# A change to a kernel

A Trainium2 kernel in raw Bass. Each change is traced through the code before it is run; then its result is given, and at the end why.

## The inputs

From the reference program:

~~~python
D_MODEL = 1024
BATCH = 1
SEQ = 256
DEPTH = 2
DEC_BATCH = 1
DEC_SEQ = 64
PAST_LEN = 512
CHUNK = 64
QBLOCK = 128
HEAD_DIM = 64
GROUP_WIDTH = D_MODEL // 4
N_GH = GROUP_WIDTH // HEAD_DIM
RMS_EPS = 1e-6
ROPE_THETA = 10000.0
LRU_WIDTH = GROUP_WIDTH
LRU_BLOCKS = N_GH
LRU_BLOCK = LRU_WIDTH // LRU_BLOCKS
CONV_W = 4
LRU_C = 8.0
MLA_HEADS = N_GH
MLA_Q_RANK = GROUP_WIDTH
MLA_KV_RANK = GROUP_WIDTH // 2
MLA_NOPE = HEAD_DIM
MLA_ROPE = HEAD_DIM // 2
MLA_V = HEAD_DIM
RET_HEADS = N_GH
RET_DK = HEAD_DIM
RET_DV = HEAD_DIM
MLSTM_HEADS = N_GH
MLSTM_DK = HEAD_DIM
MLSTM_DV = HEAD_DIM
FFN_HIDDEN = -(-8 * D_MODEL // (3 * 256)) * 256
IN_SIZES = (LRU_WIDTH, LRU_WIDTH,
            MLA_Q_RANK, MLA_KV_RANK, MLA_ROPE,
            RET_HEADS * RET_DK, RET_HEADS * RET_DK, RET_HEADS * RET_DV, RET_HEADS * RET_DV,
            MLSTM_HEADS * MLSTM_DK, MLSTM_HEADS * MLSTM_DK, MLSTM_HEADS * MLSTM_DV, MLSTM_HEADS * MLSTM_DV,
            2 * MLSTM_HEADS)
~~~

The reference program's inputs, by name, type and shape:

~~~text
x_prompt: float32 [1, 256, 1024]
x_sample: float32 [1, 64, 1024]
cache_mla_ckv: float32 [2, 1, 512, 128]
cache_mla_krope: float32 [2, 1, 512, 32]
state_lru_h: float32 [2, 1, 256]
state_lru_conv: float32 [2, 1, 3, 256]
state_ret: float32 [2, 1, 4, 64, 64]
state_mlstm_C: float32 [2, 1, 4, 64, 64]
state_mlstm_n: float32 [2, 1, 4, 64]
state_mlstm_m: float32 [2, 1, 4]
norm_mix: float32 [2, 1024]
w_in: float32 [2, 1024, 2984]
lru_conv_w: float32 [2, 4, 256]
lru_conv_b: float32 [2, 256]
lru_wa: float32 [2, 4, 64, 64]
lru_ba: float32 [2, 256]
lru_wx: float32 [2, 4, 64, 64]
lru_bx: float32 [2, 256]
lru_lambda: float32 [2, 256]
mla_q_norm: float32 [2, 256]
mla_wq_b: float32 [2, 256, 384]
mla_qn_norm: float32 [2, 64]
mla_qr_norm: float32 [2, 32]
mla_kv_norm: float32 [2, 128]
mla_kr_norm: float32 [2, 32]
mla_wkv_b: float32 [2, 128, 512]
mla_kn_norm: float32 [2, 64]
mlstm_b_if: float32 [2, 8]
out_norm: float32 [2, 1024]
w_out: float32 [2, 1024, 1024]
norm_ffn: float32 [2, 1024]
w_gu: float32 [2, 1024, 5632]
w_down: float32 [2, 2816, 1024]
~~~

## The kernel

This version passes the check below. Parts that the changes do not touch are left out, as marked.

~~~python
from contextlib import ExitStack
import numpy as np
import concourse.bass as bass
from concourse import mybir
ALU = mybir.AluOpType
ACT = mybir.ActivationFunctionType
AX = mybir.AxisListType
F32 = mybir.dt.float32
P = 128
D = 1024
KT = D // P
SEQ, DEC, PAST = 256, 64, 512
DEPTH = 2
T = SEQ + DEC
TP = 384
NT = TP // P
G = 256
H, HD = 4, 64
ROPE = 32
QR = G
KVR = 128
QD = HD + ROPE
FFN = 2816
FT = FFN // P
CONV = 4
AW = SEQ + DEC + CONV - 1
# ... lines 27 to 32 left out
LG = [float(np.log(1.0 - 2.0 ** (-5.0 - h))) for h in range(H)]
GELU = 2.0 * float(np.sqrt(2.0 / np.pi))
LN_MIN = 2.0 ** -60
SIG_MIN = -43.0
C_LX, C_LG, C_QL, C_KV, C_RQ = 0, 256, 512, 768, 928
C_RK, C_RV, C_RG = C_RQ + G, C_RQ + 2 * G, C_RQ + 3 * G
C_MQ = C_RQ + 4 * G
# ... lines 40 to 45 stand in the diff
        nonlocal n
        full = np.zeros((P, a.shape[1]), np.float32)
        full[:a.shape[0]] = a
        at[name] = (n, a.shape[1])
        parts.append(full)
        n += a.shape[1]
    i = np.arange(P)
    put("ident", np.eye(P))
    put("ones", np.ones((P, P)))
    put("headmean", (i[:, None] // HD == i[None, :] // HD) / HD)
    put("swap", (i[:, None] == (i[None, :] ^ 32)))
    diff = np.full((P, 512), -1, np.int64)
    diff[:, 0:256] = np.arange(256)[None, :] - i[:, None]
    diff[:, 256:384] = np.arange(128)[None, :] - i[:, None]
    diff[:, 448:512] = np.arange(64)[None, :] - i[:, None]
    ok = diff >= 0
    put("negmask", np.where(ok, 0.0, NEG))
    lg = np.log(1.0 - 2.0 ** (-5.0 - np.arange(H)))
    put("decay", np.concatenate([np.where(ok, np.exp(np.where(ok, diff, 0) * lg[h]), 0.0) for h in range(H)], 1))
    row_head = lambda pair: 2 * pair + i // HD
    put("cross", np.concatenate([np.exp((np.arange(DEC)[None, :] + 1.0) * lg[row_head(p)][:, None])
                                 for p in range(2)], 1))
    pos = np.concatenate([np.arange(SEQ), PAST + np.arange(DEC), np.zeros(TP - T)]).astype(np.float32)
    inv = (np.float32(10000.0) ** (-np.arange(32, dtype=np.float32) / np.float32(32))).astype(np.float32)
    ang = (pos[None, :T] * inv[i % 32][:, None]).astype(np.float32)
    put("cos_f", np.cos(ang))
    put("sin_f", np.sin(ang) * np.where(i % 64 < 32, -1.0, 1.0)[:, None])
    inv = (np.float32(10000.0) ** (-np.arange(16, dtype=np.float32) / np.float32(16))).astype(np.float32)
    ang = (pos[:, None] * inv[None, :]).astype(np.float32).reshape(NT, P, 16).transpose(1, 0, 2)
    put("cos_t", np.concatenate([np.cos(ang), np.cos(ang)], 2).reshape(P, NT * 32))
    put("sin_t", np.sin(ang).reshape(P, NT * 16))
    put("headrow", np.repeat(np.eye(H), P, 1))
    put("pairrow", np.concatenate([(row_head(p)[None, :] == np.arange(H)[:, None]) for p in range(2)], 1))
    put("early", (i[None, :] < 64) * (i[:, None] == 0))
    put("late", np.where(i[:, None] == 0, NEG, 0.0) * np.ones((1, 64)))
    return np.concatenate(parts, 1).astype(np.float32), at
NCONST = constants()[0].shape[1]
# ... lines 83 to 91 left out
def layer_uses():
# ... lines 93 to 106 left out
    fill = [("rqs0", "rqs1", "rg0"), ("rg1", "rg2"), ("rks0", "rks1", "rv0"),
            ("rv1", "rv2", "rkt0", "rkt1")]
    for h in range(H):
        u += [(f"bk{h}", (4, 5)), (f"bq{h}", (6,)), (f"bs{h}", (2, 3))]
        for n in fill[h]:
# ... lines 112 to 116 left out
    fill = ["lx0", "lx1", "lg0", "lg1"]
    for h in range(H):
        u += [(f"cs{h}", (2 + h % 2,)), (f"co{h}", (4 + h % 2,))]
        d(fill[h])
    u += [("ga0", (6,)), ("gx0_", (7,)), ("ga1", (4,)), ("gx1_", (5,)), ("cT", (4, 5)),
          ("am0", (6,)), ("am1", (7,))]
# ... lines 123 to 130 stand in the diff
         ("mv", "w_in", C_MV, 256), ("mq", "w_in", C_MQ, 256), ("mk", "w_in", C_MK, 256),
         ("rq", "w_in", C_RQ, 256), ("rk", "w_in", C_RK, 256), ("rg", "w_in", C_RG, 256),
         ("rv", "w_in", C_RV, 256), ("lx", "w_in", C_LX, 256), ("lg", "w_in", C_LG, 256)]
    c += [(f"o{i}", "w_out", 256 * i, 256) for i in range(4)]
    c += [(f"f{j}", "w_gu", P * j, P) for j in range(FT)]
    c += [(f"y{q}_{r}", "w_down", 256 * q, r) for q in range(4) for r in range(3)]
    return c
CHUNKS = weight_chunks()
CHUNK_AT = {c[0]: i for i, c in enumerate(CHUNKS)}
NCH = len(CHUNKS)
# ... lines 141 to 148 stand in the diff
            return ctx.enter_context(nc.sbuf_tensor(name, shape, F32))
        sems = {}
        def sem(name):
            if name not in sems:
                sems[name] = ctx.enter_context(nc.semaphore(name))
            return sems[name]
        ring = sb("ring", [P, SLOTS, SLOT])
        cst = sb("cst", [P, NCONST])
        _, cat = constants()
# ... lines 158 to 161 left out
        xT = sb("xT", [P, KT, T])
        hT = sb("hT", [P, KT, TP])
        mixT = sb("mixT", [P, KT, T])
        sq = mixT
# ... lines 166 to 184 left out
        one_c = sb("one_c", [P, 1])
        AR = 10624
        arena = sb("arena", [P, AR])
        def view(base, n, **kw):
            assert base + n <= AR, (base, n)
# ... lines 190 to 197 stand in the diff
            b += n
            return view(b - n, n)
        ckvT = take(KTILES * P)
        vb = take(KTILES * G).rearrange("p (k h e) -> p k h e", k=KTILES, h=H)
# ... lines 202 to 208 left out
        qlT = view(bstart, 2 * TP).rearrange("p (k n) -> p k n", k=2)
        qls = view(bstart + 2 * TP, 2 * TP).rearrange("p (k n) -> p k n", k=2)
        qsq = view(bstart, NT * H * QD).rearrange("p (t h e) -> p t h e", t=NT, h=H)
        ksq = view(bstart + 1152, G).rearrange("p (h e) -> p h e", h=H)
        kT = view(bstart, KTILES * P)
        qT = view(bstart + 896, TP)
        pr = view(bstart + 1280, 1024)
        pT = view(bstart + 2304, 1024)
# ... lines 217 to 222 left out
        ay = take(2 * AW).rearrange("p (k n) -> p k n", k=2)
        aa = take(2 * AW).rearrange("p (k n) -> p k n", k=2)
        aw = take(2 * AW).rearrange("p (k n) -> p k n", k=2)
# ... lines 226 to 245 stand in the diff
        cin = dhf[:, 0:DEPTH * 256].rearrange("p (l k a d) -> p l k a d", l=DEPTH, k=2, a=2)
        yst = sb("yst", [P, 6, NT * H])
        sst = sb("sst", [HD + 1, 2, 2, HD])
        gif = raw[0:8, 0, :]
        gl8 = raw[0:8, 1:2, :]
        lfr = raw[0:H, 2, :]
        bro = raw[0:H, 3, :]
        mro = sb("mro", [H, T])
        r1 = sb("r1", [H, TP])
        r2 = sb("r2", [H, T])
        r3 = sb("r3", [H, DEC])
        nm = sb("nm", [H, TP])
        ctm = sb("ctm", [P, NT, H])
        em = sb("em", [P, NT, H])
        glb = sb("glb", [P, H + 2 * DEC])
# ... lines 261 to 265 left out
        banks = dict(uses)
        nfill = [sum(u[1][0] == k for u in uses) for k in range(8)]
        order = {}
        seen = [0] * 8
# ... lines 270 to 272 left out
        before = {}
# ... lines 274 to 280 left out
        def wait_filled(eng, use, l):
            k = banks[use][0]
            eng.wait_ge(filled[k], l * nfill[k] + order[use])
        def claim(pe, use, l):
            for prev in before[use]:
                if prev is not None:
                    k = banks[prev][0]
                    pe.wait_ge(read[k], l * nfill[k] + order[prev])
                elif l > 0:
                    for k in {banks[last[b_]][0] for b_ in banks[use]}:
                        pe.wait_ge(read[k], l * nfill[k])
                else:
                    pe.wait_ge(sem("x_turned"), KT)
                    pe.wait_ge(sem("cols_ready"), 1)
                    pe.wait_ge(sem("ct_ready"), 1)
        def bank(use, a, n, rows_=P):
            base = banks[use][0] * 512
            return flat[0:rows_, base + a:base + a + n]
        made = {}
        per = {}
        def need(eng, name, l, n, k=None):
            assert per.setdefault(name, n) == n, name
            eng.wait_ge(sem(name), l * n + (n if k is None else k))
        def stepper(eng, chain):
            def step(ins, name=None, bank_read=None):
                if bank_read is not None:
                    use, l = bank_read
                    k = banks[use][0]
                    ins.then_inc(read[k], 1)
                    eng.wait_ge(read[k], l * nfill[k] + order[use])
                    return
                k = name or chain
                made[k] = made.get(k, 0) + 1
                ins.then_inc(sem(k), 1)
                eng.wait_ge(sem(k), made[k])
            return step
        def now_read(eng, use):
            eng.sem_inc(read[banks[use][0]], 1)
        def now_made(eng, name):
            made[name] = made.get(name, 0) + 1
            eng.sem_inc(sem(name), 1)
# ... lines 322 to 327 stand in the diff
        def row(name, n, src):
            SMALL.append((rows[r[name]:r[name] + n, 0:src.shape[-1]], src))
# ... lines 330 to 367 left out
        def _(sp):
            sp.wait_ge(sem("cleared_small"), 5)
            for dst, src in SMALL[1::2]:
                sp.dma_start(dst, src, allow_slow_non_contiguous=True).then_inc(sem("small_loaded"), 16)
            for l in range(DEPTH):
# ... lines 373 to 375 left out
                w_dn = I["w_down"][l].rearrange("(k p) n -> p k n", p=P)
                for i, (name, which, c0, n) in enumerate(CHUNKS):
# ... lines 378 to 384 stand in the diff
                        dst = slot[:, 0:KT * 256].rearrange("p (k g n) -> p k g n", k=KT, g=2)
                        for q in range(2):
                            sp.dma_start(dst[:, :, q, :], w_gu[:, :, q, c0:c0 + P]).then_inc(loaded, 16)
                    elif which == "w_down":
                        k0, k1 = 8 * n, min(8 * n + 8, FT)
                        dst = slot[:, 0:(k1 - k0) * 256].rearrange("p (k n) -> p k n", n=256)
                        hf = (k1 - k0) // 2
                        sp.dma_start(dst[:, 0:hf, :], w_dn[:, k0:k0 + hf, c0:c0 + 256]).then_inc(loaded, 16)
                        sp.dma_start(dst[:, hf:, :], w_dn[:, k0 + hf:k1, c0:c0 + 256]).then_inc(loaded, 16)
                    else:
                        src = w_in if which == "w_in" else w_out
                        dst = slot[:, 0:KT * n].rearrange("p (k n) -> p k n", k=KT)
                        for q in range(2):
                            sp.dma_start(dst[:, 4 * q:4 * q + 4, :],
                                         src[:, 4 * q:4 * q + 4, c0:c0 + n]).then_inc(loaded, 16)
        def chunk(name, l, n):
            g = l * NCH + CHUNK_AT[name]
            return ring[:, g % SLOTS, 0:(SLOT // n if n == 264 else KT) * n].rearrange("p (k n) -> p k n", n=n)
# ... lines 403 to 410 stand in the diff
            def out(dst, src):
                nout[0] += 1
# ... lines 413 to 415 left out
            for l in range(DEPTH):
# ... lines 417 to 425 left out
                out(O["s_ckv"][l, 0], ckvn[0:DEC, 2, :])
                need(pool, "krope_new", l, 1)
                out(O["p_krope"][l, 0].rearrange("(t p) c -> p t c", p=P), krr[:, 0:2, :])
                out(O["s_krope"][l, 0], krr[0:DEC, 2, :])
# ... lines 430 to 433 left out
                now_made(pool, "b_out")
                for grp in "dc":
                    for h in range(H):
# ... lines 437 to 444 left out
                        now_made(pool, "state_out")
                need(pool, "lru_x_in", l, 1)
                for s, (pre, e) in enumerate((("p", SEQ), ("s", 323))):
# ... lines 448 to 450 left out
                need(pool, "lru_scanned", l, 1)
                for s, (pre, e) in enumerate((("p", SEQ - 1), ("s", AW - 1))):
# ... lines 453 to 460 stand in the diff
                    out(O["yp"][0, t * P:(t + 1) * P, :], xtm[:, t, :])
                else:
                    out(O["ys"][0], xtm[0:DEC, 2, :])
            pool.wait_ge(sem("out_done"), 16 * nout[0])
        @block.tensor
        def _(pe):
            mm = nc.tensor.matmul
            def fill(ins, use):
                ins.then_inc(filled[banks[use][0]], 1)
# ... lines 470 to 486 left out
            def norm_sum(use, l, which):
                claim(pe, use, l)
# ... lines 489 to 491 left out
                fill(ins, use)
            def feature(use, l, name, c, m, cn=256, which=0, wait_h=False):
                claim(pe, use, l)
                wait_chunk(pe, name, l)
                w = chunk(name, l, cn)
# ... lines 497 to 509 left out
            def key_tiles(use, l, ready, n):
# ... lines 511 to 515 left out
                fill(ins, use)
            def causal_scores(use, l, h):
                claim(pe, use, l)
                q, k = qh[:, h, :], kf[:, h // 2, :]
                mm(bank(use, 0, 256), k[:, 0:128], q[:, 0:256], start=True, stop=True)
                mm(bank(use, 256, 192), k[:, 128:256], q[:, 128:320], start=True, stop=True)
                fill(mm(bank(use, 448, 64), k[:, 256:384], q[:, 256:320], start=True, stop=True), use)
            def head_out(use, l, h, wready, e, state, cross, mlstm):
                claim(pe, use, l)
                need(pe, wready, l, H, h + 1)
                w = wt[:, h % 2, :]
                o = lambda t: bank(use, t * e, e)
                mm(o(0), w[:, 0:128], vaug[:, 0, h, 0:e], start=True, stop=True)
                mm(o(1), w[:, 128:256], vaug[:, 0, h, 0:e], start=True, stop=False)
                mm(o(1), w[:, 256:384], vaug[:, 1, h, 0:e], start=False, stop=True)
                mm(o(2), w[:, 448:576], vaug[:, 2, h, 0:e], start=True, stop=False)
                mm(o(2), cross, state, start=False, stop=True)
                for s, tiles in enumerate(((0, 1), (2,))):
                    for t in tiles:
                        a, b_ = vw[:, h % 2, t, 0:e], ktm[:, t, h * HD:(h + 1) * HD]
# ... lines 536 to 538 left out
                fill(ins, use)
            def turn_out(use, l, src, ready):
                claim(pe, use, l)
# ... lines 542 to 547 left out
                fill(ins, use)
            for l in range(DEPTH):
                claim(pe, "cpT", l)
                pe.wait_ge(sem("latents_loaded"), 48 * (l + 1))
                for a in range(4):
# ... lines 553 to 558 stand in the diff
                wait_chunk(pe, "kvr", l)
                w = chunk("kvr", l, 160)
                for t in range(NT):
                    for k in range(KT):
                        ins = mm(bank("kvr", t * 160, 160), hT[:, k, t * P:(t + 1) * P], w[:, k, :],
                                 start=(k == 0), stop=(k == KT - 1))
                fill(ins, "kvr")
                feature("mif", l, "mo", 256, 8, 264)
                for t in range(NT):
                    tokens(f"mo{t}", l, "mo", 0, G, t, 264)
                for t in range(NT):
                    tokens(f"mv{t}", l, "mv", 0, G, t)
                claim(pe, "cnT", l)
# ... lines 572 to 574 left out
                fill(ins, "cnT")
                claim(pe, "qms", l)
# ... lines 577 to 582 left out
                fill(ins, "qms")
                for t in range(NT):
                    claim(pe, f"qt{t}", l)
# ... lines 586 to 588 left out
                    fill(ins, f"qt{t}")
                claim(pe, "lfr", l)
                need(pe, "log_forget", l, 1)
                fill(mm(bank("lfr", 0, T, H), ident[0:8, 4:8], gl8[:, 0, :], start=True, stop=True), "lfr")
# ... lines 593 to 716 left out
                for h in range(H):
# ... lines 718 to 722 left out
                    head_out(f"co{h}", l, h, "w_c", HD, s0c[:, l, h // 2, :], qg[:, h, :], False)
                def project(n, ks):
                    u = f"o{n}"
                    wait_chunk(pe, f"o{n // 2}", l)
                    w = chunk(f"o{n // 2}", l, 256)
                    for k in ks:
                        need(pe, f"mix{k // 2}", l, 1)
                        ins = mm(bank(u, 0, T), w[:, k, (n % 2) * P:(n % 2 + 1) * P], mixT[:, k, :],
                                 start=(k == 6), stop=(k == 1), skip_group_check=True)
                    if ks[-1] == 1:
                        fill(ins, u)
                for n in range(2):
                    claim(pe, f"o{n}", l)
                    project(n, (6, 7, 2, 3))
                need(pe, "conv_done", l, 1)
                for t in range(2):
                    for u, w in ((f"ga{t}", wa), (f"gx{t}_", wx)):
                        claim(pe, u, l)
                        fill(mm(bank(u, 0, AW), w[:, l, t, :], xc[:, t, :], start=True, stop=True), u)
                for n in range(2, 4):
                    claim(pe, f"o{n}", l)
                    project(n, (6, 7, 2, 3))
                turn_out("cT", l, ytm, "y_c")
                for n in range(4):
                    project(n, (4, 5))
                for n in range(4, 6):
                    claim(pe, f"o{n}", l)
                    project(n, (6, 7, 2, 3, 4, 5))
                need(pe, "h_sq", l, 1)
                for t in range(2):
                    claim(pe, f"am{t}", l)
                    fill(mm(bank(f"am{t}", 0, AW), C("headmean"), an[:, t, :], start=True, stop=True), f"am{t}")
                claim(pe, "o6", l)
                project(6, (6, 7, 2, 3, 4, 5))
                for n in range(7):
                    project(n, (0, 1))
# ... lines 759 to 790 stand in the diff
                    b_ = 2 * t + hf
                    for k in {banks[last[b_]][0]}:
                        pe.wait_ge(read[k], DEPTH * nfill[k])
                    for k in range(4 * hf, 4 * hf + 4):
                        need(pe, "x_new", DEPTH - 1, 2 * KT)
                        ins = nc.tensor.transpose(ps[0:w, b_, (k % 4) * P:(k % 4 + 1) * P],
                                                  xT[:, k, t * P:t * P + w], ident)
                    ins.then_inc(sem("y_turned"), 1)
        @block.scalar
        def _(act):
            step = stepper(act, "act_chain")
# ... lines 802 to 804 left out
            act.dma_start(xtm[0:DEC, 2, :], I["x_sample"][0]).then_inc(sem("x_loaded"), 16)
# ... lines 806 to 813 left out
            def rsqrt_(l, dst, src, n, rows_=P, name=None, use=None, tmp=None):
                tmp = dst if tmp is None else tmp
                step(A(tmp, src, ACT.Ln, scale=1.0 / n, bias=eps_c[0:rows_, :]), bank_read=(use, l) if use else None)
                step(A(dst, tmp, ACT.Exp, scale=-0.5), name)
            def sigmoid(x, ones, name):
                step(A(x, x, ACT.Exp, scale=-1.0))
                step(A(x, x, ACT.Ln, bias=ones))
                step(A(x, x, ACT.Exp, scale=-1.0), name)
            def squares(l, which):
                for k in range(KT):
                    if which == 0 and l == 0:
                        act.wait_ge(sem("x_turned"), k + 1)
                    elif which == 0:
                        need(act, "x_new", l - 1, 2 * KT, KT + k + 1)
# ... lines 828 to 835 left out
            for l in range(DEPTH):
# ... lines 837 to 958 left out
                for k in range(2):
                    if k == 0:
                        need(act, "mix1", l, 1)
                    step(A(xpad[:, k, 259:262], cols[:, ROWS["conv0"] + l * 6 + k:ROWS["conv0"] + l * 6 + k + 5:2], ACT.Copy))
                    wait_filled(act, f"lx{k}", l)
                    step(A(xpad[:, k, 3:259], bank(f"lx{k}", 0, SEQ), ACT.Copy))
                    step(A(xpad[:, k, 262:326], bank(f"lx{k}", SEQ, DEC), ACT.Copy), "xpad")
                    now_read(act, f"lx{k}")
                for k in range(2):
                    wait_filled(act, f"lg{k}", l)
                    step(A(lg[:, k, 0:SEQ], bank(f"lg{k}", 0, SEQ), ACT.Copy))
                    step(A(lg[:, k, AS:AW], bank(f"lg{k}", SEQ, DEC), ACT.Copy), "lg")
                    now_read(act, f"lg{k}")
# ... lines 972 to 975 left out
                sigmoid(fl(gg), one_c[:, :], "gelu_sig")
                need(act, "ri_arg", l, 4)
                sigmoid(ri[:, :, :, :].rearrange("p g k n -> p (g k n)"), one_c[:, :], "ri")
# ... lines 979 to 991 left out
                    rsqrt_(l, aw[:, t, :], bank(f"am{t}", 0, AW), 1, name="a_rstd", use=f"am{t}")
                need(act, "x_new", l, 2 * KT, KT)
# ... lines 994 to 1001 stand in the diff
                    act.wait_ge(sem("y_turned"), 2 * t + hf + 1)
                    step(A(xtm[0:w, t, hf * 512:(hf + 1) * 512], ps[0:w, 2 * t + hf, :], ACT.Copy), "y_out")
        @block.vector
        def _(dve):
            step = stepper(dve, "dve_chain")
            v = nc.vector
            step(v.memset(eps_c[:, :], EPS), "eps_set")
            step(v.memset(one_c[:, :], 1.0), "eps_set")
            step(v.memset(xtm[DEC:P, 2, :], 0.0), "x_cleared")
            for t in (hT[:, :, T:TP], kf[:, :, T:TP], wt[:, :, 512:576], qg[:, :, DEC:P], r1[:, T:TP], nm[:, T:TP],
                      qh[:, :, :]):
                step(v.memset(t, 0.0))
            step(v.memset(vaug[:, :, :, HD:HD + 1], 1.0))
            for k in range(KT):
                dve.wait_ge(sem("pre_filled"), k + 1)
                step(v.tensor_copy(xT[:, k, :], ps[:, k, 0:T]), "x_turned")
# ... lines 1018 to 1027 left out
            now_made(dve, "ct_ready")
# ... lines 1029 to 1034 left out
            z, s, s2, acc = (lamt[:, i, :] for i in (1, 0, 2, 3))
            step(v.tensor_scalar(s2, z, 2.0, None, ALU.add))
            step(v.reciprocal(acc, s2))
# ... lines 1038 to 1087 left out
            for l in range(DEPTH):
# ... lines 1089 to 1133 left out
                    step(v.tensor_scalar(gate[:, t, :], bank(f"mo{t}", 0, G), SIG_MIN, None, ALU.max), "gate_arg")
# ... lines 1135 to 1178 left out
                for i in range(KTILES):
                    need(dve, "k_squared", l, KTILES, i + 1)
                    step(v.tensor_copy(kb[:, i, :, 0:HD],
                                       bank(f"kv{i}", 0, 512).rearrange("p (h e) -> p h e", h=H)[:, :, 0:HD]),
                         bank_read=(f"kv{i}", l))
# ... lines 1184 to 1234 left out
                def rotate(n):
# ... lines 1236 to 1238 left out
                    t2 = dmx[:, 0:T]
# ... lines 1240 to 1354 left out
                step(v.tensor_scalar(ln3[:, 0, :], fl(aw), -1.0, 1.0, ALU.mult, ALU.add))
# ... lines 1356 to 1359 left out
                step(v.tensor_tensor(fl(aw), ln3[:, 0, :], ln3[:, 1, :], ALU.subtract))
                step(v.tensor_tensor(fl(aw), fl(aw), ln3[:, 2, :], ALU.add), "av")
# ... lines 1362 to 1364 left out
                for k in range(2):
                    step(v.tensor_tensor_scan(ah[:, k, 0:SEQ], aa[:, k, 0:SEQ], ay[:, k, 0:SEQ], 0.0, ALU.mult, ALU.add))
                    step(v.tensor_tensor_scan(ah[:, k, AS:AW], aa[:, k, AS:AW], ay[:, k, AS:AW], col("h0", 2 * l + k),
                                              ALU.mult, ALU.add), "lru_scanned" if k else None)
# ... lines 1369 to 1371 left out
                for k in range(2):
                    need(dve, "a_rstd", l, 2, k + 1)
                    step(v.tensor_tensor(mixT[:, k, 0:SEQ], gg[:, k, 0:SEQ], aw[:, k, 0:SEQ], ALU.mult))
                    step(v.tensor_tensor(mixT[:, k, SEQ:T], gg[:, k, AS:AW], aw[:, k, AS:AW], ALU.mult),
                         "mix0" if k else None)
                for n in range(KT):
                    wait_filled(dve, f"o{n}", l)
                    step(v.tensor_tensor(xT[:, n, :], xT[:, n, :], bank(f"o{n}", 0, T), ALU.add), "x_new")
# ... lines 1380 to 1403 stand in the diff
_INS = ["x_prompt", "x_sample", "cache_mla_ckv", "cache_mla_krope", "state_lru_h", "state_lru_conv",
        "state_ret", "state_mlstm_C", "state_mlstm_n", "state_mlstm_m",
# ... lines 1406 to 1408 left out
_STATES = [("ckv", lambda t: (t, KVR)), ("krope", lambda t: (t, ROPE)), ("lru_h", lambda t: (G,)),
           ("lru_conv", lambda t: (CONV - 1, G)), ("ret", lambda t: (H, HD, HD)),
           ("mC", lambda t: (H, HD, HD)), ("mn", lambda t: (H, HD)), ("mm", lambda t: (H,))]
_OUTS = [("yp", (1, SEQ, D)), ("ys", (1, DEC, D))]
_OUTS += [(f"{s}_{n}", (DEPTH, 1) + f(t)) for s, t in (("p", SEQ), ("s", DEC)) for n, f in _STATES]
def kernel(**inputs):
# ... lines 1415 to 1419 left out
    arrays, ins, outs = {}, {}, {}
    for name in _INS:
        a = _np.ascontiguousarray(inputs[name])
        arrays[f"in_{name}"] = a
        ins[name] = nc.dram_tensor(f"in_{name}", a.shape, _mybir.dt.from_np(a.dtype), kind="ExternalInput").ap()
    tables = constants()[0]
    arrays["in_consts"] = tables
    ins["consts"] = nc.dram_tensor("in_consts", tables.shape, _mybir.dt.float32, kind="ExternalInput").ap()
    for name, shape in _OUTS:
        outs[name] = nc.dram_tensor(f"out_{name}", shape, _mybir.dt.float32, kind="ExternalOutput").ap()
    build(nc, ins, outs)
    r = _run(nc, [arrays], core_ids=[0])
    return tuple(r.results[0][f"out_{name}"] for name, _ in _OUTS)
~~~

## The check

Each version is built for the chip and then run in the instruction-level simulator with its race detector on. The run must end, and the outputs must be finite and agree with the reference within bounds. A version can fail by a data race, a semaphore race, a deadlock, NaN or inf, wrong values, a read of memory that it has not written, or a refusal by the build. The simulator fills memory that was never written with NaN and refuses most reads of bytes that still belong to an earlier tile. The race detector takes semaphore waits and drains, with what follows from them, as order. Queue order serves between TensorE's matmuls and transposes, except in the row-tile case below; on another engine it does not order a compute instruction's write after an earlier compute instruction's read, whatever the distance. It also counts as data races, when nothing orders them, two engines on one PSUM bank and 32-partition quadrant, reads included; two matmuls from different row tiles of one tiling mode into one bank and quadrant; and two Pool instructions in which different Q7 cores both read or both write the same 16 partitions, the cores being counted from each operand's start partition. A wait on an engine's compute instruction covers its earlier compute instructions. Most reads of SBUF or PSUM bytes last written under another tensor's name are refused, padding included.

## Change 1, to the kernel above

~~~diff
--- before.py
+++ after.py
@@ -40,6 +40,10 @@
 C_MK, C_MV, C_MO, C_IF = C_MQ + G, C_MQ + 2 * G, C_MQ + 3 * G, C_MQ + 4 * G
 SLOT = KT * 264
 SLOTS = 5
+HT = T // 2
+NQ = KT // 2
+MIXES = FT + 3 * NQ
+MSLOTS = 3
 def constants():
     parts, at, n = [], {}, 0
     def put(name, a):
@@ -123,8 +127,9 @@
     u += [(f"o{n}", (n,)) for n in range(KT)]
     u += [("ms2", (0,))]
     for j in range(FT):
-        u += [(f"fg{j}", ((0, 2, 5)[j % 3],)), (f"fu{j}", ((1, 3, 6)[j % 3],))]
-    u += [(f"y{n}", ((7, 4, 5, 6)[n % 4],)) for n in range(KT)]
+        u += [(f"fa{j}", (3 * (j % 2),)), (f"fb{j}", (3 * (j % 2) + 1,)), (f"fc{j}", (3 * (j % 2) + 2,))]
+    for q in range(NQ):
+        u += [(f"ya{q}", (3 * (q % 2),)), (f"yb{q}", (3 * (q % 2) + 1,)), (f"yc{q}", (3 * (q % 2) + 2,))]
     return u
 def weight_chunks():
     c = [("ql", "w_in", C_QL, 256), ("kvr", "w_in", C_KV, 160), ("mo", "w_in", C_MO, 264),
@@ -141,8 +146,8 @@
 LAST_USE = {"kvr": "kvr", "ql": "ql1", "mo": "mo2", "mv": "mv2", "mq": "mq1", "mk": "mk1", "rq": "rq1",
             "rk": "rk1", "rg": "rg2", "rv": "rv2", "lx": "lx1", "lg": "lg1"}
 LAST_USE.update({f"o{i}": f"o{2 * i + 1}" for i in range(4)})
-LAST_USE.update({f"f{j}": f"fu{j}" for j in range(FT)})
-LAST_USE.update({f"y{q}_{r}": f"y{2 * q + 1}" for q in range(4) for r in range(3)})
+LAST_USE.update({f"f{j}": f"fc{j}" for j in range(FT)})
+LAST_USE.update({f"y{q}_2": f"yc{q}" for q in range(NQ)})
 def build(nc, I, O):
     with ExitStack() as ctx:
         def sb(name, shape):
@@ -190,8 +195,11 @@
             return arena[:, base:base + n]
         xtm = view(0, NT * D).rearrange("p (t n) -> p t n", t=NT)
         aT = view(0, FT * T).rearrange("p (j n) -> p j n", j=FT)
-        fe = view(FT * T, 3 * T).rearrange("p (j n) -> p j n", j=3)
-        fs = view(FT * T + 3 * T, T)
+        cb = view(FT * T, 4 * T).rearrange("p (j n) -> p j n", j=2)
+        fe = view(FT * T + 4 * T, 2 * T).rearrange("p (j n) -> p j n", j=2)
+        u34 = view(FT * T + 6 * T, T)
+        p1c = view(FT * T + 7 * T, T).rearrange("p (j n) -> p j n", j=2)
+        u2 = view(FT * T + 8 * T, HT)
         b = 0
         def take(n):
             nonlocal b
@@ -226,20 +234,33 @@
         an = take(2 * AW).rearrange("p (k n) -> p k n", k=2)
         ln3 = take(6 * AW).rearrange("p (g n) -> p g n", g=3)
         ah = take(2 * AW).rearrange("p (k n) -> p k n", k=2)
-        qh = sb("qh", [P, H, T])
-        kf = sb("kf", [P, 2, TP])
-        raw = sb("raw", [P, 4, T])
+        WORK = 10770
+        work = sb("work", [P, WORK])
+        wk = 0
+        def part(*shape):
+            nonlocal wk
+            n = int(np.prod(shape))
+            wk += n
+            assert wk <= WORK, wk
+            names = " ".join("abc"[:len(shape)])
+            return work[:, wk - n:wk].rearrange(f"p ({names}) -> p {names}", **dict(zip("abc", shape)))
+        qh = part(H, T)
+        kf = part(2, TP)
+        raw = part(4, T)
         raws = [raw[:, n, :] for n in range(4)]
-        ktm = sb("ktm", [P, NT, G])
-        vaug = sb("vaug", [P, NT, H, HD + 1])
-        gate = sb("gate", [P, NT, G])
-        dmx = sb("dmx", [P, 512])
-        dh = sb("dh", [P, 2, 512])
-        wt = sb("wt", [P, 2, 576])
-        vw = sb("vw", [P, 2, NT, HD + 1])
-        qg = sb("qg", [P, H, P])
-        ytm = sb("ytm", [P, NT, H, HD])
-        ybm = sb("ybm", [P, NT, H, HD])
+        ktm = part(NT, G)
+        vaug = part(NT, H, HD + 1)
+        gate = part(NT, G)
+        dmx = part(512)
+        dh = part(2, 512)
+        wt = part(2, 576)
+        vw = part(2, NT, HD + 1)
+        qg = part(H, P)
+        ytm = part(NT, H, HD)
+        ybm = part(NT, H, HD)
+        sums = work[:, 0:MSLOTS * 3 * 512].rearrange("p (m s k n) -> p m s k n", m=MSLOTS, s=3, k=4)
+        a3 = work[:, MSLOTS * 3 * 512:MSLOTS * 3 * 512 + (FT // 2) * 3 * HT].rearrange("p (k s n) -> p k s n", s=3, n=HT)
+        h3 = mixT[:, :, :].rearrange("p k n -> p (k n)")[:, 0:3 * 4 * HT].rearrange("p (s k n) -> p s k n", s=3, k=4)
         dhf = dh[:, :, :].rearrange("p a n -> p (a n)")
         ysq = dhf[:, 0:NT * G].rearrange("p (t h e) -> p t h e", t=NT, h=H)
         rows = gate[0:NROWS, 0, 0:P]
@@ -322,6 +343,12 @@
         def wait_bank_read(eng, use, l):
             k = banks[use][0]
             eng.wait_ge(read[k], l * nfill[k] + order[use])
+        def wait_used(eng, name, l):
+            if name in LAST_USE:
+                wait_filled(eng, LAST_USE[name], l)
+            else:
+                q, r = int(name[1]), int(name[3])
+                eng.wait_ge(sem("y_used"), l * 2 * NQ + 2 * q + r + 1)
         block = ctx.enter_context(nc.Block())
         SMALL = []
         r = ROWS
@@ -378,7 +405,7 @@
                     g = l * NCH + i
                     if g >= SLOTS:
                         old = g - SLOTS
-                        wait_filled(sp, LAST_USE[CHUNKS[old % NCH][0]], old // NCH)
+                        wait_used(sp, CHUNKS[old % NCH][0], old // NCH)
                     slot = ring[:, g % SLOTS, :]
                     loaded = sem(f"loaded{g % SLOTS}")
                     if which == "w_gu":
@@ -403,8 +430,29 @@
         def wait_chunk(eng, name, l):
             g = l * NCH + CHUNK_AT[name]
             eng.wait_ge(sem(f"loaded{g % SLOTS}"), 32 * (g // SLOTS + 1))
+        MIX_CHUNKS = [f"f{j}" for j in range(FT)] + [f"y{q}_{r}" for q in range(NQ) for r in range(3)]
+        def quarters(name, l):
+            g = l * NCH + CHUNK_AT[name]
+            n = 3 if name.endswith("_2") else 4
+            return ring[:, g % SLOTS, 0:n * 512].rearrange("p (k j g n) -> p k j g n", j=2, g=2, n=P), n
         @block.gpsimd
         def _(pool):
+            step = stepper(pool, "pool_chain")
+            def mix_weights(l, i):
+                name = MIX_CHUNKS[i]
+                w, n = quarters(name, l)
+                s2, s3, s4 = (sums[:, i % MSLOTS, s, 0:n, :] for s in range(3))
+                if i < MSLOTS:
+                    wait_filled(pool, "co3", l)
+                else:
+                    wait_used(pool, MIX_CHUNKS[i - MSLOTS], l)
+                wait_chunk(pool, name, l)
+                a11, a12, a21, a22 = w[:, :, 0, 0, :], w[:, :, 1, 0, :], w[:, :, 0, 1, :], w[:, :, 1, 1, :]
+                tt = nc.gpsimd.tensor_tensor
+                step(tt(s3, a11, a21, ALU.subtract))
+                step(tt(a21, a21, a22, ALU.add))
+                step(tt(s2, a21, a11, ALU.subtract))
+                step(tt(s4, a12, s2, ALU.subtract), "mixed")
             for n, t in enumerate((rows[:, :], cin[:, :, :, :, :], ct[:, :, :, :], wa[:, :, :, :], wx[:, :, :, :])):
                 nc.gpsimd.memset(t, 0.0).then_inc(sem("cleared_small"), 1)
             nout = [0]
@@ -453,8 +501,16 @@
                     for k in range(2):
                         out(O[pre + "_lru_h"][l, :, k * P:(k + 1) * P].rearrange("b p -> p b"),
                             ah[:, k, e:e + 1])
+                mix_weights(l, 0)
                 pool.wait_ge(sem("out_done"), 16 * nout[0])
                 now_made(pool, "a_out")
+                for i in range(1, MIXES):
+                    mix_weights(l, i)
+                if l + 1 < DEPTH:
+                    wait_filled(pool, f"yc{NQ - 1}", l)
+                    for t, val in ((qh[HD:P, 0::2, :], 0.0), (qh[0:HD, 1::2, :], 0.0), (kf[:, :, T:TP], 0.0),
+                                   (wt[:, :, 512:576], 0.0), (qg[:, :, DEC:P], 0.0), (vaug[:, :, :, HD:HD + 1], 1.0)):
+                        step(nc.gpsimd.memset(t, val), "recleared")
             for t in range(NT):
                 pool.wait_ge(sem("y_out"), 2 * (t + 1))
                 if t < 2:
@@ -553,6 +609,8 @@
                     ins = nc.tensor.transpose(bank("cpT", a * P, P), pckv[:, a, :], ident)
                 fill(ins, "cpT")
                 norm_sum("ms1", l, 0)
+                if l > 0:
+                    pe.wait_ge(sem("recleared"), 6 * l)
                 for p in range(2):
                     feature(f"ql{p}", l, "ql", p * P, P, wait_h=(p == 0))
                 claim(pe, "kvr", l)
@@ -759,32 +817,83 @@
                 claim(pe, "o7", l)
                 project(7, (6, 7, 2, 3, 4, 5, 0, 1))
                 norm_sum("ms2", l, 1)
+                def product(use, l, i, p, right, opens, closes):
+                    w, n = quarters(MIX_CHUNKS[i], l)
+                    at = {1: 0, 2: 2, 6: 1, 5: 0, 7: 1, 3: 0, 4: 1}[p]
+                    if p in (3, 5, 6, 7):
+                        need(pe, "mixed", l, MIXES, i + 1)
+                    for k in range(n):
+                        left = {1: w[:, k, 0, 0, :], 2: w[:, k, 1, 0, :], 3: sums[:, i % MSLOTS, 2, k, :],
+                                4: w[:, k, 1, 1, :], 5: w[:, k, 0, 1, :], 6: sums[:, i % MSLOTS, 0, k, :],
+                                7: sums[:, i % MSLOTS, 1, k, :]}[p]
+                        ins = mm(bank(use, at * HT, HT), left, right(k), start=(opens and k == 0 and at == 0),
+                                 stop=(closes and k == n - 1), skip_group_check=True)
+                    return ins
+                def hidden_units(j):
+                    wait_chunk(pe, f"f{j}", l)
+                    fa, fb, fc = f"fa{j}", f"fb{j}", f"fc{j}"
+                    def raw_h(jj, t):
+                        def right(k):
+                            if j == 0:
+                                need(pe, "normed", l, 2 * KT, KT + 2 * k + jj + 1)
+                            return hT[:, 2 * k + jj, t * HT:(t + 1) * HT]
+                        return right
+                    def h_sum(n, made_n):
+                        def right(k):
+                            if j == 0 and k == 0:
+                                need(pe, "h_sums", l, 4, made_n)
+                            return hT[:, 2 * k, HT:T] if n is None else h3[:, n, k, :]
+                        return right
+                    claim(pe, fa, l)
+                    product(fa, l, j, 1, raw_h(0, 0), True, True)
+                    product(fa, l, j, 2, raw_h(1, 0), True, True)
+                    if j > 0:
+                        fill(product(fa, l, j, 6, h_sum(1, 3), True, True), fa)
+                    else:
+                        claim(pe, fc, l)
+                        product(fc, l, j, 3, raw_h(1, 1), True, True)
+                    claim(pe, fb, l)
+                    product(fb, l, j, 5, h_sum(0, 1), True, True)
+                    fill(product(fb, l, j, 7, h_sum(None, 2), True, True), fb)
+                    if j > 0:
+                        claim(pe, fc, l)
+                        product(fc, l, j, 3, raw_h(1, 1), True, True)
+                    else:
+                        fill(product(fa, l, j, 6, h_sum(1, 3), True, True), fa)
+                    fill(product(fc, l, j, 4, h_sum(2, 4), True, True), fc)
                 for j in range(FT):
-                    for q, u in enumerate((f"fg{j}", f"fu{j}")):
+                    hidden_units(j)
+                for q in range(NQ):
+                    ya, yb, yc = f"ya{q}", f"yb{q}", f"yc{q}"
+                    for u in (ya, yb, yc):
                         claim(pe, u, l)
-                        wait_chunk(pe, f"f{j}", l)
-                        w = chunk(f"f{j}", l, 256)
-                        for k in range(KT):
-                            if j == 0 and q == 0:
-                                need(pe, "normed", l, 2 * KT, KT + k + 1)
-                            ins = mm(bank(u, 0, T), w[:, k, q * P:(q + 1) * P], hT[:, k, 0:T],
-                                     start=(k == 0), stop=(k == KT - 1))
-                        fill(ins, u)
-                for q in range(4):
-                    us = (f"y{2 * q}", f"y{2 * q + 1}")
-                    for u in us:
-                        claim(pe, u, l)
-                    for k in range(FT):
-                        if k % 8 == 0:
-                            wait_chunk(pe, f"y{q}_{k // 8}", l)
-                        if q == 0:
-                            need(pe, "hidden", l, FT, k + 1)
-                        w = chunk(f"y{q}_{k // 8}", l, 256)
-                        for s, u in enumerate(us):
-                            ins = mm(bank(u, 0, T), w[:, k % 8, s * P:(s + 1) * P], aT[:, k, :],
-                                     start=(k == 0), stop=(k == FT - 1), skip_group_check=True)
-                            if k == FT - 1:
-                                fill(ins, u)
+                    for r in range(3):
+                        i = FT + 3 * q + r
+                        wait_chunk(pe, f"y{q}_{r}", l)
+                        opens, closes = r == 0, r == 2
+                        def raw_a(jj, t, r=r, q=q):
+                            def right(k):
+                                if q == 0:
+                                    need(pe, "hidden", l, FT // 2, 4 * r + k + 1)
+                                return aT[:, 2 * (4 * r + k) + jj, t * HT:(t + 1) * HT]
+                            return right
+                        def a_sum(n, r=r):
+                            return lambda k: aT[:, 2 * (4 * r + k), HT:T] if n is None else a3[:, 4 * r + k, n, :]
+                        product(ya, l, i, 1, raw_a(0, 0), opens, closes)
+                        product(ya, l, i, 2, raw_a(1, 0), opens, closes)
+                        ins = product(ya, l, i, 6, a_sum(1), opens, closes)
+                        if closes:
+                            fill(ins, ya)
+                        product(yb, l, i, 5, a_sum(0), opens, closes)
+                        ins = product(yb, l, i, 7, a_sum(None), opens, closes)
+                        if closes:
+                            fill(ins, yb)
+                        product(yc, l, i, 3, raw_a(1, 1), opens, closes)
+                        ins = product(yc, l, i, 4, a_sum(2), opens, closes)
+                        if closes:
+                            fill(ins, yc)
+                        else:
+                            ins.then_inc(sem("y_used"), 1)
             for t in range(NT):
                 w = P if t < 2 else DEC
                 for hf in range(2):
@@ -994,8 +1103,15 @@
                 squares(l, 1)
                 norm_stat("ms2", l)
                 for j in range(FT):
+                    wait_filled(act, f"fa{j}", l)
+                    if j == 0:
+                        need(act, "arena_f", l, 1)
+                    step(A(p1c[:, j % 2, :], bank(f"fa{j}", 0, HT), ACT.Copy), "p1_copied")
                     need(act, "fe_arg", l, FT, j + 1)
-                    sigmoid(fe[:, j % 3, :], one_c[:, :], "fe")
+                    sigmoid(fe[:, j % 2, :], one_c[:, :], "fe")
+                for q in range(NQ):
+                    wait_filled(act, f"ya{q}", l)
+                    step(A(p1c[:, q % 2, :], bank(f"ya{q}", 0, HT), ACT.Copy), "p1_copied")
             for t in range(NT):
                 w = P if t < 2 else DEC
                 for hf in range(2):
@@ -1380,24 +1496,65 @@
                     now_read(dve, f"o{n}")
                 normalise(l, 1, "norm_ffn")
                 dve.wait_ge(sem("a_out"), l + 1)
-                def gate_arg(j):
-                    wait_filled(dve, f"fg{j}", l)
-                    step(v.tensor_scalar(fe[:, j % 3, :], bank(f"fg{j}", 0, T), SIG_MIN, None, ALU.max), "fe_arg")
-                for j in range(FT):
-                    if j == 0:
-                        gate_arg(0)
-                    if j + 1 < FT:
-                        gate_arg(j + 1)
+                now_made(dve, "arena_f")
+                h_at = lambda j, t: hT[:, j::2, t * HT:(t + 1) * HT]
+                step(v.tensor_tensor(h3[:, 0], h_at(0, 1), h_at(0, 0), ALU.subtract), "h_sums")
+                step(v.tensor_tensor(h_at(0, 1), h_at(1, 1), h_at(0, 1), ALU.subtract), "h_sums")
+                step(v.tensor_tensor(h3[:, 1], h_at(1, 1), h3[:, 0], ALU.subtract), "h_sums")
+                step(v.tensor_tensor(h3[:, 2], h_at(1, 0), h3[:, 1], ALU.subtract), "h_sums")
+                def gate_up(j):
+                    fa, fb, fc = f"fa{j}", f"fb{j}", f"fc{j}"
+                    c = cb[:, j % 2, :]
+                    p1 = p1c[:, j % 2, :]
+                    need(dve, "p1_copied", l, FT + NQ, j + 1)
+                    step(v.tensor_tensor(u2, p1, bank(fa, HT, HT), ALU.add))
+                    step(v.tensor_tensor(c[:, 0:HT], p1, bank(fa, 2 * HT, HT), ALU.add), bank_read=(fa, l))
+                    wait_filled(dve, fb, l)
+                    step(v.tensor_tensor(u34.rearrange("p (t n) -> p t n", t=2),
+                                         bank(fb, 0, T).rearrange("p (t n) -> p t n", t=2),
+                                         u2.unsqueeze(1).broadcast_to([P, 2, HT]), ALU.add))
+                    step(v.tensor_tensor(c[:, 3 * HT:4 * HT], u34[:, HT:T], bank(fb, 0, HT), ALU.add), bank_read=(fb, l))
+                    wait_filled(dve, fc, l)
+                    step(v.tensor_tensor(c[:, HT:3 * HT], u34, bank(fc, 0, T), ALU.add), bank_read=(fc, l))
+                    step(v.tensor_scalar(fe[:, j % 2, :], c[:, 0:T], SIG_MIN, None, ALU.max), "fe_arg")
+                def gated(j):
+                    c = cb[:, j % 2, :]
                     need(dve, "fe", l, FT, j + 1)
-                    e = fe[:, j % 3, :]
-                    step(v.tensor_tensor(fs, e, bank(f"fg{j}", 0, T), ALU.mult), bank_read=(f"fg{j}", l))
-                    wait_filled(dve, f"fu{j}", l)
-                    step(v.tensor_tensor(aT[:, j, :], fs, bank(f"fu{j}", 0, T), ALU.mult), "hidden")
-                    now_read(dve, f"fu{j}")
-                for n in range(KT):
-                    wait_filled(dve, f"y{n}", l)
-                    step(v.tensor_tensor(xT[:, n, :], xT[:, n, :], bank(f"y{n}", 0, T), ALU.add), "x_new")
-                    now_read(dve, f"y{n}")
+                    step(v.tensor_tensor(c[:, 0:T], fe[:, j % 2, :], c[:, 0:T], ALU.mult))
+                    step(v.tensor_tensor(aT[:, j, :], c[:, 0:T], c[:, T:2 * T], ALU.mult))
+                    if j % 2 == 1:
+                        k = j // 2
+                        a11, a12, a21, a22 = (aT[:, 2 * k + jj, t * HT:(t + 1) * HT] for jj in range(2) for t in range(2))
+                        t1, t2, t4 = (a3[:, k, n, :] for n in range(3))
+                        step(v.tensor_tensor(t1, a12, a11, ALU.subtract))
+                        step(v.tensor_tensor(a12, a22, a12, ALU.subtract))
+                        step(v.tensor_tensor(t2, a22, t1, ALU.subtract))
+                        step(v.tensor_tensor(t4, a21, t2, ALU.subtract), "hidden")
+                for j in range(FT + 1):
+                    if j < FT:
+                        gate_up(j)
+                    if j > 0:
+                        gated(j - 1)
+                for q in range(NQ):
+                    ya, yb, yc = f"ya{q}", f"yb{q}", f"yc{q}"
+                    p1 = p1c[:, q % 2, :]
+                    x11, x22 = xT[:, 2 * q, 0:HT], xT[:, 2 * q + 1, HT:T]
+                    mid = xT[:, 2 * q:2 * q + 2, :].rearrange("p k n -> p (k n)")[:, HT:3 * HT]
+                    need(dve, "p1_copied", l, FT + NQ, FT + q + 1)
+                    step(v.tensor_tensor(u2, p1, bank(ya, HT, HT), ALU.add))
+                    step(v.tensor_tensor(x11, x11, p1, ALU.add))
+                    step(v.tensor_tensor(x11, x11, bank(ya, 2 * HT, HT), ALU.add), bank_read=(ya, l))
+                    wait_filled(dve, yb, l)
+                    step(v.tensor_tensor(u34.rearrange("p (t n) -> p t n", t=2),
+                                         bank(yb, 0, T).rearrange("p (t n) -> p t n", t=2),
+                                         u2.unsqueeze(1).broadcast_to([P, 2, HT]), ALU.add))
+                    step(v.tensor_tensor(x22, x22, u34[:, HT:T], ALU.add))
+                    step(v.tensor_tensor(x22, x22, bank(yb, 0, HT), ALU.add), bank_read=(yb, l))
+                    step(v.tensor_tensor(mid, mid, u34, ALU.add))
+                    wait_filled(dve, yc, l)
+                    step(v.tensor_tensor(mid, mid, bank(yc, 0, T), ALU.add), "x_new")
+                    now_made(dve, "x_new")
+                    now_read(dve, yc)
         for k, n in per.items():
             assert made.get(k, 0) == n * DEPTH, (k, made.get(k), n)
         return len(sems)
~~~

### Trace

1. The diff in order.
- Constants: HT=160, NQ=4, MIXES=34, MSLOTS=3.
- Uses: fa/fb/fc and ya/yb/yc on banks 0–5.
- LAST_USE: fc{j}; only y{q}_2 is kept, to yc{q}.
- Arena: fe/fs become cb, fe, u34, p1c, u2.
- `work` holds thirteen former tensors; sums and a3 alias it; h3 aliases mixT.
- `wait_used` with semaphore y_used; SP calls it.
- Pool: `mix_weights` (mixed, pool_chain) and reclears.
- PE: products and the recleared wait.
- ACT: p1c copies.
- DVE: h_sums, gate_up, gated, and a new output stage.

2. Do the views fit? In `work`: qh 0–1280, kf –2048, raw –3328, ktm –4096, vaug –4876, gate –5644, dmx –6156, dh –7180, wt –8332, vw –8722, qg –9234, ytm –10002, ybm –10770. This equals WORK and the old sum, so SBUF does not grow. sums takes 0–4608; a3 takes 11·3·160=5280, up to 9888. The arena ends at 7040+2560+160=9760, below 10624. h3 takes 1920 of mixT's 2560.

3. Is the algebra right? Weights: slot rows are (k j g n), j being contraction parity and g the output half. a12 is `w[:, :, 1, 0, :]`, a21 is `w[:, :, 0, 1, :]`. The Pool forms S3=a11−a21, S1=a21+a22 in place, S2=S1−a11, S4=a12−S2. Right side: T1=B12−B11, T3=B22−B12 in place, T2=B22−T1, and `h3[:, 2]`=B21−T2, which is −T4. Then u2=P1+P6; u34 holds U2+P5 and U2+P7; C11=P1+P2, C22=U3+P5, the middle is (U4+P3, U3+P4'). With P4' negated, C21=U3−P4 is met. c[0:T] is the gate and c[T:2T] is up. For xT, `[:, HT:3*HT]` of two joined rows is C12 then C21. All agree.

4. Do the PSUM flags work with three products in one bank? Bank fa has P1 at 0, P6 at 160, P2 at 320, ending at 480. Only P1's k=0 has `start`. The Trainium skill's PSUM page states that this clears the whole bank's bits over the written quadrants, and that a later write without it overwrites where the bit is clear and then adds. P2 and P6 follow P1. P5 opens fb and P3 opens fc. At j=0 the order P1,P2,P3,P5,P7,P6,P4 keeps this, and no second start enters fa. For y, r=0 opens and r=1,2 only add. The idiom holds.

5. Are the fills the last writes? fa fills on P6, fb on P7, fc on P4. At j=0 P6 comes later but carries the fill. ya/yb/yc fill at r=2. DVE and ACT both read fa: DVE waits for p1_copied, so the two reads do not meet, and `read` increments on DVE's last fa read. Claims reuse a bank two units later: j=20 on bank 0, j=21 on bank 3, ya0 on 0. ms2 precedes fa0 on bank 0.

6. Can p1c be overwritten early? ACT writes p1c[j%2] after fa{j}, which needs the read of fa{j−2}. That increment sits on `c[:, 0:HT]`, the last p1 read. For ya it comes on the third step, after both p1 reads. ya0 shares parity with j=20. At j=0 `arena_f` follows a_out. cb and fe are reused after gated(j−2), which finishes in iteration j−1. No overlap.

7. Counts. p1_copied 22+4=26 per layer; mixed 34; h_sums 4, asked as 1,2,3,4 for T1,T3,T2,−T4; hidden 11, last ask 4·2+2+1=11. x_new is KT from the o stage, then 2 per q: 16. The build's closing assertion is satisfied by these.

8. Is hT overwritten while PE reads it? DVE writes even tiles at HT:T. The raw reads are (0,0), (1,0), (1,1); none touches that half. Columns T:TP stay zero. h3 replaces sq only after ms2's statistics came back through ACT to DVE, so PE's reads of sq are over. The next layer's squares wait x_new, after all h3 reads.

9. Ring lifetime. Pool writes a21 in the slot; PE reads it only in P5 after `mixed`. P1, P2 and P4 read quarters the Pool never writes. SP refills on fc{j}, yc{q}, or y_used = 8l+2q+r+1, incremented on P4 for r=0,1. These all follow the mix. sums slot i%3 waits for use of i−3: i=3 waits fc0, i=22 (y0_0) waits fc19, i=33 waits the use of chunk 30, y2_2, through yc2. The a21 rewrite comes after the step on s3. y{q}_2 has six rows, so n=3 and pairs 8–10.

10. Does the Pool deadlock? Mix 0 stands before a_out and needs co3 plus f0. f0 is chunk 16, whose slot waits chunk 11, lg1's fill. PE reaches both without a_out. Mix 5 needs fc0, which needs h_sums, which need a_out, already issued after mix 0. The layer-end wait on yc3 needs only mixes already done. ACT copies p1(j) before waiting on fe_arg(j), and DVE's gate_up(j+1) needs p1(j+1) after sigmoid(j), while gated(j) follows. No cycle.

11. Who still reads the bytes under sums after co3? qh, kf, ktm and vaug feed PE's head products, finished at co3. raw's DVE readers for the later lines are left out. a3 overlays vaug's tail, gate, dmx, dh, wt, vw, qg and ytm; DVE writes it after the o stage, normalisation and a_out, so PE, ACT and output DMA reads are behind.

12. What must survive into layer 1? The initial memsets in `work` are kf pad, wt pad, qg pad, qh and vaug ones. The reclears restore exactly these; qh needs only the opposite halves, its data halves being rewritten. hT, r1 and nm are outside. The memsets wait yc3, so PE has stopped reading sums and a3. PE waits recleared ≥ 6 before ql; the data writers of these tensors come after that. A memset starting at 64 and the later full memsets starting at 0 give different Q7 cores the same partitions, but each `step` waits.

13. Operands. DVE has one PSUM input each time; Pool has SBUF only. `u2.unsqueeze(1).broadcast_to` has stride zero on a source. The name `work` covers all its aliases, so no foreign-name read arises.

14. The part 8960–9760 of the new arena stretch (u34, p1c, u2) now stays live through the output stage. ckvT at 0–896 does not meet it, but the placement of some latents is left out; the verdict cannot rest on that. The riskiest access is the Pool's in-place a21 and sums write, closed by `need(pe, "mixed", l, MIXES, i + 1)` and `wait_used`. No printed fault remains, so the forecast is that this version passes.

Verdict before the run: it passes the check (chance of passing: 82 in 100).

### Result

The version passed the check. It also gave the right result on a Trainium2 chip.

## Why change 1 passed

A near version failed with a data race:

~~~text
RaceCondition: Serialization hazard (Pool instruction with Q7 core 0 writing SBUF partitions 64-79 then Pool instruction with Q7 core 4 writing SBUF partitions 64-79): the earlier instruction is Pool instruction #188 and engine Pool is only synchronized with Pool instructions through #187 when the current instruction issues; two Q7 cores both reading, or both writing, the same 16 SBUF partitions at the same time can corrupt data and hang the Pool engine (seen on trn2 hardware). Make the Pool engine wait for the earlier instruction's completion before it issues the current one.
Earlier instruction:
[cut]
~~~

From that version to this one:

~~~diff
--- before.py
+++ after.py
@@ -511,5 +511,5 @@
                     for t, val in ((qh[HD:P, 0::2, :], 0.0), (qh[0:HD, 1::2, :], 0.0), (kf[:, :, T:TP], 0.0),
                                    (wt[:, :, 512:576], 0.0), (qg[:, :, DEC:P], 0.0), (vaug[:, :, :, HD:HD + 1], 1.0)):
-                        nc.gpsimd.memset(t, val).then_inc(sem("recleared"), 1)
+                        step(nc.gpsimd.memset(t, val), "recleared")
             for t in range(NT):
                 pool.wait_ge(sem("y_out"), 2 * (t + 1))
~~~

The place that could most easily have broken is the new re-clear at the end of layer 0. Its six Pool memsets start at different partitions. `qh[HD:P, 0::2, :]` starts at 64, so Q7 core 0 writes partitions 64-79. `qh[0:HD, 1::2, :]` covers only 0-63 and shares nothing with it. `kf[:, :, T:TP]` starts at 0 over all 128 partitions, so core 4 writes 64-79.

In the near version each memset carried only `.then_inc(sem("recleared"), 1)`, and Pool never waited on it. The message names core 0, then core 4, on 64-79, with Pool synchronized only through #187 and #188 as the earlier instruction. #188 is the memset starting at 64; the current one is likely the `kf` memset, as the text naming it is cut.

Here `step(nc.gpsimd.memset(t, val), "recleared")` goes through `stepper(pool, "pool_chain")`, which adds `eng.wait_ge(sem(k), made[k])` after each increment. The deciding rule comes from the message: Pool must wait for the earlier instruction's completion when different cores both read, or both write, the same 16 partitions. The GPSIMD page supports it in part: consecutive Pool instructions are no barrier between cores. PE's own `pe.wait_ge(sem("recleared"), 6 * l)` does not order these six Pool memsets against each other.

The trace in hindsight. One step has a false list: step 12 gives the initial memsets in `work` without Pool's memsets of `rows`, a view of `gate`, and of `cin`, a view of `dh`. The slip does no harm, since `rows` and `cin` lie in bytes that layer 0 itself overwrites and need no re-clear. Step 12 still decided it: it named start partitions 64 and 0, the later full memsets and the wait inside `step`, which is exactly what the near version lacked. Step 14 ranked the a21 and sums write as riskiest, while the near failure lay in the re-clear.

Recounted: `work` 10770, a3 end 9888, `mixed` 34, `p1_copied` 26, `x_new` 16, each per layer; the six re-clear memsets run once, after layer 0, because of `if l + 1 < DEPTH:`.

Steps 11, 12 and 14 rested partly on left-out lines: the late readers of `raw`, the layer 1 data writers, and the arena placement. The pass settles these for the checker, and the right result on the chip agrees.

To carry over. When memsets move to Pool and their operands start at different partitions, work out which Q7 core takes each 16 partitions and check that Pool itself waits between overlapping ones. An increment that only another engine waits on does not by itself order them.
